# A change to a kernel

A Trainium2 kernel in raw Bass. Each change is traced through the code before it is run; then its result is given, and at the end why.

## The inputs

From the reference program:

~~~python
D_MODEL = 1024
BATCH = 1
SEQ = 256
DEPTH = 2
DEC_BATCH = 8
DEC_SEQ = 4
PAST_LEN = 2048
PAGE_SIZE = 128
N_MIXERS = 2
N_MLSTM_LAYERS = (DEPTH + 1) // 2
N_NSA_LAYERS = DEPTH // 2
NORM_EPS = 1e-6
M_HEADS = 8
M_DK = D_MODEL // 16
M_DV = D_MODEL // M_HEADS
M_CHUNK = 64
M_PROJ = 2 * M_HEADS * M_DK + 2 * M_HEADS * M_DV + 2 * M_HEADS
A_HEADS = 16
A_KV = 4
A_REP = A_HEADS // A_KV
A_DH = D_MODEL // A_HEADS
ROT_DIM = A_DH // 4
ROPE_THETA = 500000.0
CMP_STRIDE = 16
CMP_LEN = 2 * CMP_STRIDE
CMP_HID = A_DH
SEL_BLK = 64
N_SEL = 16
WINDOW = 512
SEL_QBLK = 64
WIN_QBLK = 128
A_QW = A_HEADS * A_DH
A_KVW = 3 * 2 * A_KV * A_DH
A_PROJ = A_QW + A_KVW + 3 * A_HEADS
ATTN_SCALE = A_DH ** -0.5
P_HEADS = 8
P_NKEYS = 128
P_EXPERTS = P_NKEYS * P_NKEYS
P_QDIM = 256
P_TOPK = 16
P_TOK_BLK = 256
kernel_name = 'hybrid_mlstm_nsa_peer_step'
~~~

## The kernel

This version passes the check below. Parts that the changes do not touch are left out, as marked.

~~~python
from contextlib import ExitStack
import numpy as np
import concourse.bass as bass
from concourse import mybir
F32 = mybir.dt.float32
I32 = mybir.dt.int32
U32 = mybir.dt.uint32
ALU = mybir.AluOpType
ACT = mybir.ActivationFunctionType
AX = mybir.AxisListType
P = 128
D = 1024
DC = D // P
# ... lines 14 to 17 left out
TILES = [(0, 128), (128, 128), (256, NDEC)]
NT = len(TILES)
# ... lines 20 to 32 left out
def constants():
# ... lines 34 to 42 left out
    put("ident", np.eye(P))
# ... lines 44 to 48 left out
    put("last", (i == P - 1)[:, None] * np.ones((1, P)))
# ... lines 50 to 75 left out
    put("stack32", [[float(p % NDEC == t) for t in range(NDEC)] for p in range(P)])
    head = ("tri", "tri_dec", "mask", "mask_dec", "sel_head", "last", "last_dec", "last_state", "seq_q", "seq_k",
# ... lines 78 to 85 left out
HEAD = ("tri", "tri_dec", "mask", "mask_dec", "sel_head", "last", "last_dec", "last_state", "seq_q", "seq_k",
# ... lines 87 to 124 left out
def norm_stage(nc, name, M, gain_b, gain_in, h):
    with Stage(nc, name) as st:
# ... lines 127 to 134 left out
        groups = [(t, g) for t in range(NT) for g in range(DC // 4)]
        with nc.Block() as block:
            @block.vector
            def _(dve):
                step = Chain(dve, vec)
                for t, (_, n) in enumerate(TILES):
# ... lines 141 to 145 left out
                for t, (_, n) in enumerate(TILES):
# ... lines 147 to 152 left out
            def _(pe):
                for k, (t, g) in enumerate(groups):
# ... lines 155 to 158 left out
                    for c in range(4):
                        mm = pe.transpose(tr[k % 4][:, c, 0:n], h[0:n, t, (4 * g + c) * P:(4 * g + c + 1) * P],
                                          M.ident[0:n, 0:n])
                    mm.then_inc(turned, 1)
            @block.scalar
            def _(act):
                for t, (_, n) in enumerate(TILES):
                    act.wait_ge(mean_ready, t + 1)
                    act.activation(ss[0:n, t:t + 1], ss[0:n, NT + t:NT + t + 1], ACT.Sqrt).then_inc(root_ready, 1)
                for k, (t, g) in enumerate(groups):
# ... lines 169 to 174 left out
def project_stage(nc, name, M, weight, jobs, gain, loads, keep, banks, beside):
    w_view = weight.rearrange("(c p) n -> p c n", p=P)
    with Stage(nc, name) as st:
# ... lines 178 to 181 left out
        def load(sp, j):
            col, n, _, _ = jobs[j]
            sp.dma_start(w[:, j % WRING, :, 0:n], w_view[:, :, col:col + n]).then_inc(w_in[j % WRING], 16)
# ... lines 185 to 195 left out
        for j, (col, n, kind, dst) in enumerate(jobs):
# ... lines 197 to 199 left out
        with nc.Block() as block:
# ... lines 201 to 209 left out
            def _(pe):
                for q, (j, k) in enumerate(outs):
# ... lines 212 to 229 left out
            def _(act):
                for q, (j, k) in enumerate(outs):
                    _, n, kind, dst = jobs[j]
                    place, func, scale = dst(k)
# ... lines 234 to 239 left out
                    act.activation(place, src, func, scale=scale).then_inc(stored, 1)
                    beside.act(act, q)
class GateChain:
# ... lines 243 to 248 left out
    def __init__(self, st, M, gates, bias, k_T, m_nat, m_T, loads_done):
        self.M, self.gates, self.bias, self.k_T, self.m_nat, self.m_T = M, gates, bias, k_T, m_nat, m_T
# ... lines 251 to 270 left out
        (self.vec, self.sca, self.az_ready, self.l_ready, self.mm, self.cp, self.arg_ready, self.w_ready, self.kn_mm,
         self.kn_cp, self.prep, self.biased, self.spread_out) = (st.sem(n) for n in (
             "g_vec", "g_sca", "az_ready", "l_ready", "gate_mm", "gate_cp", "arg_ready", "w_ready", "kn_mm", "kn_cp",
             "prep", "biased", "spread_out"))
        self.tri = [M.c("tri"), M.c("tri"), M.c("tri_dec")]
        self.last = [M.c("last"), M.c("last"), M.c("last_dec")]
    def turn(self, pe, t):
# ... lines 278 to 280 left out
        for c in range(4):
            mm = pe.transpose(self.ps[0:n, c * P:(c + 1) * P], self.k_T[:, c, t0:t0 + n], self.M.ident[:, :])
        mm.then_inc(self.kn_mm, 1)
    def product(self, pe, t, k):
        n, ps, ident = TILES[t][1], self.ps, self.M.ident
# ... lines 286 to 290 left out
        elif k == 1:
            mm = pe.transpose(ps[0:MH, 0:n], self.g[0:n, t, :], ident[0:n, 0:n])
        elif k == 2:
            mm = pe.transpose(ps[0:n, 0:MH], self.top_T[:, t, 0:n], ident[0:MH, 0:MH])
        elif k == 3:
            mm = pe.matmul(ps[0:n, 0:MH], self.last[t][0:n, 0:n], self.top[0:n, t, :], start=True, stop=True)
        elif k == 4:
            mm = pe.transpose(ps[0:MH, 0:n], self.m_all[0:n, t, :], ident[0:n, 0:n])
        elif k == 5:
            mm = pe.matmul(ps[0:n, 0:MH], self.last[t][0:n, 0:n], self.m_all[0:n, t, :], start=True, stop=True)
        else:
            pe.wait_ge(self.w_ready, t + 1)
            if t < 2:
                mm = pe.matmul(ps[:, 0:MH], self.M.c("last"), self.w_all[:, 0, t, :], start=True, stop=True)
# ... lines 305 to 316 left out
    def weights(self, act, t):
        n = TILES[t][1]
        act.wait_ge(self.arg_ready, t + 1)
        act.activation(self.w_all[0:n, :, t, :], self.arg[0:n, :, t, :], ACT.Exp).then_inc(self.w_ready, 1)
    def act(self, act, q):
        if q == self.TURN_AT:
            act.wait_ge(self.az_ready, 1)
            act.activation(self.z[:, 2], self.z[:, 1], ACT.Exp, scale=-1.0).then_inc(self.sca, 1)
# ... lines 325 to 328 left out
    def answer(self, dve, step, t, k):
# ... lines 330 to 336 left out
        elif k == 2:
# ... lines 338 to 348 left out
            if t:
                self.spread(dve, t)
# ... lines 351 to 363 left out
        elif k == 7:
# ... lines 365 to 368 left out
            dve.wait_ge(self.w_ready, t + 1)
# ... lines 370 to 373 left out
    def spread(self, dve, t):
        n = TILES[t][1]
        if t == 2:
            dve.wait_ge(self.biased, 2)
        dve.tensor_tensor(self.by_head[:, t % 2, :, 0:n], self.ntop_T[:, t, None, 0:n].to_broadcast([MH, MH, n]),
                          self.M.ident[0:MH, 0:MH, None].to_broadcast([MH, MH, n]), ALU.mult).then_inc(self.spread_out, 1)
    def dve(self, dve, stored):
# ... lines 381 to 395 left out
        for t, (t0, n) in enumerate(TILES):
# ... lines 397 to 404 left out
def mlstm_stage(nc, M, I, O, hid, w_out, w_out_in):
    with Stage(nc, "mx") as outer:
# ... lines 407 to 458 left out
        with Stage(nc, "mr") as st:
# ... lines 460 to 482 left out
            pooled, spread, gained, kws_ready = (st.sem(n) for n in ("pooled", "spread", "gained", "kws_ready"))
            cm = {n: M.c(n) for n in ("tri", "tri_dec", "mask", "mask_dec", "sel_head", "last", "last_dec",
# ... lines 485 to 487 left out
            with nc.Block() as block:
                @block.tensor
                def _(pe):
                    pe.wait_ge(loads_done, 16 * LOADS)
                    def biases(t, half):
# ... lines 493 to 500 left out
                        pe.matmul(out, M.ident[0:n, 0:n], mask[t][0:n, None, 0:n].to_broadcast([n, 4, n]), start=False,
                                  stop=True).then_inc(biased, 1)
                    biases(0, 0)
                    for t, (t0, n) in enumerate(TILES):
# ... lines 505 to 512 left out
                        if t == 2:
                            pe.wait_ge(spread, 1)
# ... lines 515 to 551 left out
                    pe.transpose(ps_a[0:5 * MH, 0:P], norm_cols[:], M.ident).then_inc(rows_turned, 1)
                @block.gpsimd
                def _(pool):
# ... lines 555 to 564 left out
                    pool.nop().then_inc(spread, 1)
                    pool.wait_ge(loads_done, 16 * LOADS)
                    for t, (_, n) in enumerate(TILES):
# ... lines 568 to 575 left out
                def carry_of(act, t, h):
# ... lines 577 to 579 left out
                    act.activation(carry[0:n, u % 2, :], ps_n[u % 2][0:n, 2 * P:2 * P + VW], ACT.Copy,
                                   scale=w_all[0:n, 0, t, h:h + 1]).then_inc(carried, 1)
                @block.scalar
                def _(act):
# ... lines 584 to 588 left out
                    for t, (t0, n) in enumerate(TILES):
# ... lines 590 to 608 left out
                def _(dve):
# ... lines 610 to 636 left out
                    def weigh(u):
                        n = TILES[u // MH][1]
                        dve.wait_ge(weighed, u + 1)
                        dve.wait_ge(scored, u + 1)
                        if u >= 2:
                            dve.wait_ge(summed, u - 1)
                        dve.tensor_tensor(PT[0:n, u % 2, 0:n], ps_s[u % 2][0:n, 0:n], W[0:n, u % 2, 0:n],
                                          ALU.mult).then_inc(probs, 1)
                    chain.spread(dve, 0)
                    chain.answer(dve, step, 0, GP)
                    for t, (t0, n) in enumerate(TILES):
                        if t + 1 < NT:
                            chain.answer(dve, step, t + 1, 0)
                        weigh(t * MH)
                        for h in range(MH):
                            u = t * MH + h
                            hp, hb = h // 2, 64 * (h % 2)
                            if h + 1 < MH:
                                weigh(u + 1)
# ... lines 656 to 720 left out
GRP = 4
RU, RV = 9, 9
COLS = [P, P, P // 4]
NCOL = sum(COLS)
COL0 = [0, P, 2 * P]
# ... lines 726 to 731 left out
SLOTS = 6
# ... lines 733 to 741 left out
def first_beat(slot):
    return 2 * slot + min(max(slot - BRISK[0], 0), BRISK[1] - BRISK[0]) + max(slot - DENSE, 0)
def beats_of(slot):
    return range(first_beat(slot), first_beat(slot + 1))
# ... lines 746 to 756 left out
def tick(clock, work, slot):
    for beat in beats_of(slot):
        clock.now = beat
        next(work, None)
# ... lines 761 to 774 left out
class Shared:
    def __init__(self, nc, st, M, I, O, h, idx, gate, quarter_idx, added):
        self.nc, self.M, self.I, self.O, self.h, self.idx, self.gate = nc, M, I, O, h, idx, gate
# ... lines 778 to 782 left out
        self.side = st.ps("side", [P, 4, 512])
        self.bank = [self.side[:, i] for i in range(4)]
# ... lines 785 to 828 left out
    def norm_turn(self, pe, i, t, g):
        n = TILES[t][1]
        pe.wait_ge(self.h_ready, i + 1)
        for c in range(4):
            mm = pe.transpose(self.bank[g][:, c * n:(c + 1) * n],
                              self.h[0:n, t, (4 * g + c) * P:(4 * g + c + 1) * P], self.M.ident[0:n, 0:n])
# ... lines 835 to 839 left out
class CachedBlocks:
    START = 38
    UNIT = 2 * CSTR
    TILES = 4
    def __init__(self, st, S, first, more):
        self.S, self.first = S, first
# ... lines 846 to 863 left out
        I = self.S.I
# ... lines 865 to 870 left out
        with self.S.nc.allow_non_contiguous_dma(reason="128 biases"):
# ... lines 872 to 886 left out
    def turn(self, pe, q):
# ... lines 888 to 893 left out
        for l in range(2):
            for a in range(2):
                mm = pe.transpose(self.bank[q % 4][:, (2 * l + a) * P:(2 * l + a + 1) * P], tile[:, k, l, c, a, :],
                                  self.S.M.ident)
# ... lines 898 to 947 left out
    def squash(self, act, b, c):
        act.wait_ge(self.pre_ready, 2 * b + c + 1)
        act.activation(self.hid[:, c, :, 0:N_CMP], self.pre[:, c, :, 0:N_CMP], ACT.Gelu, bias=self.b1[:, c:c + 1]
# ... lines 951 to 989 left out
NP_JOBS = [(AQW + br * 2 * GD, WB) for br in range(3)] + [(AQW + AKVW, 3 * AH), (0, WB), (WB, WB)]
NP_AT = [[0, 9, 18, 27, 29, 38], [0, 6, 12, 18, 20, 26]]
NP_LEN = [6, 6, 6, 2, 6, 6]
class Projection:
    def __init__(self, st, S):
        self.S = S
# ... lines 996 to 1011 left out
    def side(self, t):
        return 0 if t < 2 else 1
    def pe(self, pe, at, beat, t):
        S, s, n = self.S, t // 2, TILES[t][1]
        yield from S.norm_pe(pe, at, beat, 2 * t + 3, t)
        w0 = beat + 8
        for j, (_, cols) in enumerate(NP_JOBS):
# ... lines 1019 to 1034 left out
    def turn(self, pe, t, k):
        S, n = self.S, TILES[t][1]
# ... lines 1037 to 1042 left out
        for r in range(4):
# ... lines 1044 to 1047 left out
            mm = pe.transpose(S.bank[k % 2][:, r * n:(r + 1) * n], src, S.M.ident[0:n, 0:n])
        mm.then_inc(self.turned, 1)
    def act(self, act, at, beat, t):
        S, s, n, t0 = self.S, t // 2, TILES[t][1], TILES[t][0]
# ... lines 1052 to 1054 left out
        for j, (_, cols) in enumerate(NP_JOBS):
# ... lines 1056 to 1075 left out
    def copy(self, act, t, k):
        S, s, n, t0 = self.S, t // 2, TILES[t][1], TILES[t][0]
# ... lines 1078 to 1084 left out
        act.activation(dst, src, ACT.Copy, scale=ADH ** -0.5 if k < 2 else 1.0).then_inc(self.copied, 1)
    def rotate(self, dve, step, t, x):
# ... lines 1087 to 1092 left out
        for k, (a, b) in enumerate(((x1, cos), (x2, sin), (x2, cos), (x1, sin))):
# ... lines 1094 to 1102 left out
        S, s, n = self.S, t // 2, TILES[t][1]
# ... lines 1104 to 1118 left out
    def load(self, sp, t, k):
        w_in = self.S.I["nsa_w_in"][0].rearrange("(c p) n -> p c n", p=P)
        col, cols = NP_JOBS[k]
        sp.dma_start(self.ring[t // 2][:, k % 2, :, 0:cols], w_in[:, :, col:col + cols]).then_inc(self.S.w_in[k % 2], 16)
    def put_rows(self, sp, t, br):
        S, n, t0, O = self.S, TILES[t][1], TILES[t][0], self.S.O
# ... lines 1125 to 1138 left out
        S, n = self.S, TILES[t][1]
# ... lines 1140 to 1149 left out
class PromptWork:
    def __init__(self, st, S, proj):
        self.S, self.proj = S, proj
# ... lines 1153 to 1193 left out
    def compress_pe(self, pe, at, beat, t):
        S, n = self.S, 8 * (t + 1)
        for e in range(2):
# ... lines 1197 to 1201 left out
            for c in range(2):
                for kk in range(4):
                    for l in range(2):
                        for a in range(2):
                            at0 = (((c * 4 + kk) * 2 + l) * 2 + a) * n
                            mm = pe.transpose(S.bank[e][:, at0:at0 + n], tile[:, kk, l, c, a, :], S.M.ident[0:n, 0:n])
# ... lines 1208 to 1234 left out
    def compressed_pe(self, pe, at, beat, t):
        S, n = self.S, 8 * t + 7
        q_T, ident = self.proj.q_T[0], S.M.ident
# ... lines 1238 to 1245 left out
        for k in range(4):
# ... lines 1247 to 1251 left out
            for c in range(4):
                mm = pe.transpose(S.bank[1 + k % 2][0:n, c * P:(c + 1) * P], self.cs[:, 4 * k + c, 0:n], ident)
# ... lines 1254 to 1264 left out
    def scores(self, pe, t, u, half):
        S, nk = self.S, P * (t + 1)
# ... lines 1267 to 1273 left out
        s = S.side[:, 0:2].rearrange("p a b -> p (a b)")
        for r in range(AR) if t == 0 else (2 * half, 2 * half + 1):
            pe.matmul(s[:, r * nk:(r + 1) * nk], self.proj.q_T[0][d0:d0 + ADH, g // 2, r, :],
                      self.proj.k_T[d0:d0 + ADH, br - 1, g // 2, 0:nk], start=True, stop=False)
            mm = pe.matmul(s[:, (r + 1) * nk - P:(r + 1) * nk], S.M.ident, S.M.c("causal"), start=False, stop=True)
        if t == 0 or half == 1:
            mm.then_inc(self.scored, 1)
    def turn_e(self, pe, t, u, kt):
        S, nk = self.S, P * (t + 1)
# ... lines 1283 to 1286 left out
        for r in range(AR):
            mm = pe.transpose(S.bank[2][:, r * P:(r + 1) * P], self.e[:, r * nk + kt * P:r * nk + (kt + 1) * P],
                              S.M.ident)
        mm.then_inc(self.e_turned, 1)
    def values(self, pe, t, u):
        S = self.S
# ... lines 1293 to 1322 left out
    def out_pe(self, pe, at, beat, t):
        S = self.S
        for g in range(2):
            yield from at(beat + g)
            pe.wait_ge(self.stored, 8 * t + 8)
            for c in range(4):
                mm = pe.transpose(S.bank[g][:, c * P:(c + 1) * P], self.proj.q[:, (4 * g + c) * P:(4 * g + c + 1) * P],
                                  S.M.ident)
# ... lines 1331 to 1362 left out
    def compress_act(self, act, at, beat, t):
        S, n = self.S, 8 * (t + 1)
# ... lines 1365 to 1373 left out
        for c in range(2):
            act.activation(self.by_block(self.hid, n)[:, AG * c:AG * c + AG, 0:n - 1],
                           self.by_block(self.pre, n)[:, AG * c:AG * c + AG, 0:n - 1], ACT.Gelu,
# ... lines 1377 to 1383 left out
        S, n = self.S, 8 * (t + 1)
# ... lines 1385 to 1393 left out
        S, n = self.S, 8 * t + 7
# ... lines 1395 to 1403 left out
        S, n = self.S, 8 * t + 7
# ... lines 1405 to 1428 left out
    def exps(self, act, t, u):
        S, nk = self.S, P * (t + 1)
# ... lines 1431 to 1435 left out
        s = S.side[:, 0:2].rearrange("p a b -> p (a b)")
# ... lines 1437 to 1463 left out
    def maxima(self, dve, t, u):
        S, nk = self.S, P * (t + 1)
# ... lines 1466 to 1468 left out
        dve.tensor_reduce(self.nmax[:, u % 2], S.side[:, 0:2].rearrange("p a b -> p (a b)")[:, 0:AR * nk].rearrange(
# ... lines 1470 to 1497 left out
        S = self.S
# ... lines 1499 to 1511 left out
        S = self.S
# ... lines 1513 to 1525 left out
        S, proj, n = self.S, self.proj, 8 * (t + 1)
        I = S.I
# ... lines 1528 to 1537 left out
        with S.nc.allow_non_contiguous_dma(reason="128 biases"):
# ... lines 1539 to 1562 left out
class Ranks:
    def __init__(self, st, S):
        self.S = S
# ... lines 1566 to 1588 left out
    def top16(self, dve, values, top, index, groups, chunk):
        vec, n0 = self.vec[0], self.vec[1]
        self.vec[1] = n0 + 5 * groups
        for s in range(5):
            for k in range(groups):
                if s:
                    dve.wait_ge(vec, n0 + (s - 1) * groups + k + 1)
# ... lines 1596 to 1605 left out
        dve.wait_ge(vec, n0 + 5 * groups)
# ... lines 1607 to 1635 left out
    def gates(self, dve, r, n, col):
# ... lines 1637 to 1641 left out
        self.step(dve, dve.tensor_tensor(self.S.gate[:, col:col + n * PTOP].rearrange("p (h k) -> p h k", h=n), e, share,
                                         ALU.mult))
    def dve(self, dve, at, beat, r, n, scored, col, sc, chunk):
        yield from at(beat)
        b = beat
        for _ in self.rank(dve, r, n, scored, sc, chunk):
# ... lines 1648 to 1650 left out
        self.gates(dve, r, n, col)
# ... lines 1652 to 1654 left out
    def place(self, pool, at, beat, r, n, col, chunk):
# ... lines 1656 to 1672 left out
        step(pool.tensor_copy(self.S.idx[:, col:col + n * PTOP].rearrange("p (h k) -> p h k", h=n), part[:, 0, 0:n]))
        pool.nop().then_inc(self.placed, 1)
class RouteWork:
    def __init__(self, st, S, proj, ranks):
        self.S, self.proj, self.ranks = S, proj, ranks
# ... lines 1678 to 1686 left out
    def passes(self, beat, t):
        chunk = self.CHUNK[t]
        span = self.ranks.late(4, chunk) + 3
        return [(beat + self.RANK + span * m, LAYER0_RANKS + 2 * t + m, COL0[t] + 64 * m, chunk) for m in range(2)]
    def length(self, t):
        return self.RANK + 2 * self.ranks.late(4, self.CHUNK[t]) + 8
    def turn_keys(self, pe, k):
        S = self.S
# ... lines 1695 to 1699 left out
        for c in range(4):
            mm = pe.transpose(S.bank[k % 2][:, c * P:(c + 1) * P], self.keys[:, 4 * k + c, :], S.M.ident)
        mm.then_inc(self.keys_turned, 1)
    def pe(self, pe, at, beat, t):
        S = self.S
# ... lines 1705 to 1731 left out
        S = self.S
# ... lines 1733 to 1748 left out
        S = self.S
# ... lines 1750 to 1770 left out
        for first, r, _, chunk in self.passes(beat, t):
            yield from self.ranks.act(act, at, first, r, 4, chunk)
        S.leave(act, self.ranks.expd, LAYER0_RANKS + 2 * t + 2)
    def dve(self, dve, at, step, beat, t):
        S = self.S
# ... lines 1776 to 1778 left out
        for m, (first, r, col, chunk) in enumerate(self.passes(beat, t)):
            yield from self.ranks.dve(dve, at, first, r, 4, 2 * NJ + 1 + NJ * t + 2 * m + 2, col, self.ranks.sc, chunk)
    def pool(self, pool, at, beat, t):
        for first, r, col, chunk in self.passes(beat, t):
            yield from self.ranks.place(pool, at, first, r, 4, col, chunk)
        self.S.leave(pool, self.ranks.placed, LAYER0_RANKS + 2 * t + 2)
    def sync(self, sp, t):
        S, I = self.S, self.S.I
# ... lines 1787 to 1793 left out
class DecodeWork:
# ... lines 1795 to 1798 left out
        self.S, self.proj, self.ranks, self.M, self.I, self.h = S, proj, ranks, S.M, S.I, S.h
        self.beat = beat
# ... lines 1801 to 1855 left out
    def last(self, p):
        return PARTS[p][2] == (3 if PARTS[p][0] == 0 else 0)
    def news(self, p):
        return sum(self.last(i) for i in range(p + 1))
    def pool(self, pool, at):
        cached = self.I["cache_sel_kv"][0].rearrange("a (n l) c g d -> (a n) (l c g d)", l=PTOK)
        def load(p):
            _, u, q = PARTS[p]
            for b2 in range(2):
                slot = (2 * p + b2) % SLOTS
                pool.indirect_dma_start(self.rows[:, slot, :], None, cached, bass.IndirectOffsetOnAxis(
                    ap=self.S.quarter_idx[:, q, 2 * u + b2:2 * u + b2 + 1], axis=0)).then_inc(self.landed[slot], 16)
# ... lines 1868 to 1879 left out
    def blocks_pe(self, pe, at):
        S, M = self.S, self.M
        ps, ps_o = self.bank[0], self.bank[1]
        for u in range(4):
# ... lines 1884 to 1898 left out
            pe.transpose(self.bank[2][:, 0:P], self.p[:], M.ident).then_inc(self.b_turned, 1)
# ... lines 1900 to 1905 left out
    def turn(self, pe, p, k):
        e, b2, a = 4 * p + k, k // 2, k % 2
        slot = (2 * p + b2) % SLOTS
        if a == 0:
            if PARTS[p][0] == 0:
                pe.wait_ge(self.landed[slot], 16 * ((2 * p + b2) // SLOTS + 1))
            else:
                pe.wait_ge(self.window_in[slot], 16 * ((2 * (p - 16) + b2) // SLOTS + 1))
# ... lines 1914 to 1917 left out
        for l in range(PTOK):
            mm = pe.transpose(self.turn_bank[e % 2][:, l * P:(l + 1) * P], self.tiles[:, slot, l, 0, a * P:(a + 1) * P],
                              self.M.ident)
# ... lines 1921 to 1930 left out
        br, u, _ = PARTS[p]
# ... lines 1932 to 1937 left out
    def turn_e(self, pe, p):
        pe.wait_ge(self.expd, p + 1)
        s = self.s[:, p % 2, :]
        if self.last(p):
            if p:
                pe.wait_ge(self.extracted, p)
            pe.transpose(self.bank[3][0:NDEC, GD:GD + P], s[:, PROWS:PROWS + NDEC], self.M.ident)
        for l in range(PTOK):
            mm = pe.transpose(self.bank[2][:, l * P:(l + 1) * P], s[:, l * P:(l + 1) * P], self.M.ident)
        mm.then_inc(self.e_turned, 1)
    def values(self, pe, p, half):
        br, u, _ = PARTS[p]
# ... lines 1950 to 1953 left out
        end = self.last(p)
# ... lines 1955 to 1965 left out
    def parts_pe(self, pe, at):
        n, period = len(PARTS), self.PB
        for beat in range(self.PART0, self.PART0 + period * n + 18):
# ... lines 1969 to 1981 left out
            if r == 8 and self.last(p):
                self.new_keys(pe, p)
    def out_pe(self, pe, at):
        M = self.M
        yield from at(self.OUT)
        pe.wait_ge(self.mixed, 1)
        for c in range(DC):
            mm = pe.transpose(self.bank[0][:, c * NDEC:(c + 1) * NDEC], self.parts[:, 0, c * P:(c + 1) * P],
                              M.ident[0:NDEC, 0:NDEC])
# ... lines 1991 to 2002 left out
        M = self.M
# ... lines 2004 to 2044 left out
    def parts_act(self, act, at):
        n, period = len(PARTS), self.PB
        for beat in range(self.PART0, self.PART0 + period * n + 15):
# ... lines 2048 to 2052 left out
            if r == 0 and 0 <= q < n:
# ... lines 2054 to 2056 left out
                if self.last(q):
# ... lines 2058 to 2061 left out
            if r == 0 and 0 <= q < n and self.last(q) and PARTS[q][0] == 0:
# ... lines 2063 to 2065 left out
            if r == 0 and 0 <= q < n:
                act.wait_ge(self.maxed, q + 1)
                width = PROWS + (NDEC if self.last(q) else 0)
# ... lines 2069 to 2072 left out
        M, S, ranks = self.M, self.S, self.ranks
# ... lines 2074 to 2106 left out
        M = self.M
# ... lines 2108 to 2153 left out
    def mask(self, dve, p):
        br, u, _ = PARTS[p]
# ... lines 2156 to 2168 left out
        if self.last(p):
# ... lines 2170 to 2172 left out
    def maxima(self, dve, p):
        width = PROWS + (NDEC if self.last(p) else 0)
# ... lines 2175 to 2193 left out
        br, u, _ = PARTS[p]
# ... lines 2195 to 2209 left out
    def parts_dve(self, dve, at, step):
        n, period = len(PARTS), self.PB
        for beat in range(self.PART0, self.PART0 + period * n + 17):
# ... lines 2213 to 2222 left out
            if r == 2 and 0 <= q < n and self.last(q):
                self.join_scales(dve, step, q)
            if r == 4 and 0 <= q < n and self.last(q):
                self.join_parts(dve, step, q)
    def dve(self, dve, at, step):
        M, S = self.M, self.S
# ... lines 2229 to 2253 left out
    def sync(self, sp):
        S, I, proj = self.S, self.I, self.proj
# ... lines 2256 to 2261 left out
        def load_window(p):
            _, u, _ = PARTS[p]
            sp.wait_ge(self.summed, p - 2)
            for b2 in range(2):
                slot = (2 * p + b2) % SLOTS
                sp.dma_start(self.rows[:, slot, :], window[2 * u + b2].rearrange("(n l) c g d -> n (l c g d)", l=PTOK)
                             ).then_inc(self.window_in[slot], 16)
# ... lines 2269 to 2304 left out
class FirstRoute:
    def __init__(self, st, S, ranks, keys, u_ring, v_ring, more, acc, w_out_in, d_scores):
        self.S, self.ranks, self.w_out_in = S, ranks, w_out_in
# ... lines 2308 to 2325 left out
        S, I = self.S, self.S.I
# ... lines 2327 to 2331 left out
    def turn_hid(self, pe, t, g):
        S, n = self.S, TILES[t][1]
        chunks = range(4 * g, 4 * g + 4) if t < 2 else range(DC)
        bank = self.bank[2 * t + g]
        for k, c in enumerate(chunks):
            mm = pe.transpose(bank[:, k * n:(k + 1) * n], S.h[0:n, t, c * P:(c + 1) * P], S.M.ident[0:n, 0:n])
# ... lines 2338 to 2344 left out
    def turn_keys(self, pe, k):
        for c in range(4):
            mm = pe.transpose(self.bank[k % 2][:, c * P:(c + 1) * P], self.keys[:, 4 * k + c, :], self.S.M.ident)
# ... lines 2348 to 2378 left out
        S, sc_copied = self.S, self.ranks.sc_copied
# ... lines 2380 to 2479 left out
        S = self.S
# ... lines 2481 to 2498 left out
        for t in (1, 2):
            for g in range(2):
                t0, n = TILES[t]
                S.norm_copy(act, t, t, g, self.h_T[:, :, t0:t0 + n])
        self.ranks.softmax(act, 0, 4)
        act.wait_ge(self.added, 6)
    def act_rest(self, act):
        self.store_rest(act, 0)
        self.store(act, 3)
        for j in (2, 3):
            self.copy_scores(act, j)
        self.copy_scores_rest(act, 0)
        self.store_rest(act, 1)
        self.copy_scores_rest(act, 1)
    def side_act(self, act, at):
        S = self.S
        yield from at(8)
        self.store_rest(act, 2)
        yield from at(10)
        self.copy_scores_rest(act, 2)
        for j in range(1, 4):
            yield from at(10 + j)
            act.activation(S.h[NDEC * j:NDEC * j + NDEC, NT - 1, :], S.h[0:NDEC, NT - 1, :], ACT.Copy)
        yield from at(17)
        self.store_rest(act, 3)
        yield from at(19)
        self.copy_scores_rest(act, 3)
        act.activation(self.sc[4], self.bank[1].rearrange("p (c k) -> p c k", c=4), ACT.Copy
                       ).then_inc(self.ranks.sc_copied, 1)
        S.leave(act, self.ranks.sc_copied, 2 * NJ + 1)
    def add(self, dve, t):
        n = TILES[t][1]
        for a in range(2):
            dve.wait_ge(self.summed, 2 * t + a + 1)
            x = self.S.M.x[0:n, t, a * WB:(a + 1) * WB]
            dve.tensor_tensor(x, self.bank[(6, 2, 4)[t] + a][0:n, :], x, ALU.add).then_inc(self.added, 1)
        dve.wait_ge(self.added, 2 * t + 2)
    def dve(self, dve, step):
        S = self.S
        self.add(dve, 0)
        S.norm_square(dve, step, 0, 0)
        S.norm_scale(dve, step, 0, 0, self.gain)
        for k, _ in enumerate(self.ranks.rank(dve, 0, 4, 2, self.sc[0], 4)):
            if k == self.MIDDLE:
                for t in (1, 2):
                    self.add(dve, t)
                    S.norm_square(dve, step, t, t)
            if k == self.MIDDLE + 1:
                for t in (1, 2):
                    S.norm_scale(dve, step, t, t, self.gain)
        self.ranks.gates(dve, 0, 4, COL0[0])
    MIDDLE = 12
    PASSES = [(0, 4, COL0[0]), (1, 4, COL0[0] + 64), (2, 4, COL0[1]), (3, 4, COL0[1] + 64), (4, 2, COL0[2])]
    SCORED = [2, 4, 6, 8, 9]
    def beat(self, r):
        return 1 + 39 * (r - 1)
    def side_dve(self, dve, at):
        for r, n, col in self.PASSES[1:]:
            yield from self.ranks.dve(dve, at, self.beat(r), r, n, self.SCORED[r], col, self.sc[r], 2)
    def softmaxes(self, act, at):
        for r, n, col in self.PASSES[1:]:
            yield from self.ranks.act(act, at, self.beat(r), r, n, 2)
    def pool(self, pool):
        for _ in self.ranks.place(pool, now, 0, 0, 4, COL0[0], 2):
            pass
    def side_pool(self, pool, at):
        for r, n, col in self.PASSES[1:]:
            yield from self.ranks.place(pool, at, self.beat(r), r, n, col, 2)
class SideWork:
    def __init__(self, st, S, u_ring, v_ring, more, acc, w_out_in):
        self.S = S
        q_blk = st.sb("q_blk", [P, DEC_B, 2, 2 * AR * DEC_S])
        d_scores = inside(q_blk[:].rearrange("p b a j -> p (b a j)"), 0, [P, 4, P])
        self.proj = Projection(st, S)
        self.prompt = PromptWork(st, S, self.proj)
        self.ranks = Ranks(st, S)
        self.route = RouteWork(st, S, self.proj, self.ranks)
        keys = (self.route.keys_in, self.route.keys_turned, self.route.keys_copied)
        self.first = FirstRoute(st, S, self.ranks, keys, u_ring, v_ring, more, acc, w_out_in, d_scores)
        self.cached = CachedBlocks(st, S, self.first, [more[:, 0], more[:, 1]])
# ... lines 2579 to 2585 stand in the diff
        self.decode = DecodeWork(st, S, self.proj, self.ranks, max(beat, first_beat(DENSE)), q_blk, more[:, 0])
    def pool(self, pool, at):
        yield from together(self.first.side_pool(pool, at), self.cached.pool(pool, at))
        for t, (_, second) in enumerate(self.beats):
            yield from self.route.pool(pool, at, second, t)
        yield from self.decode.pool(pool, at)
    def pe(self, pe, at):
        yield from self.first.side_pe(pe, at)
        yield from self.cached.pe(pe, at)
        for t, (first, second) in enumerate(self.beats):
            yield from self.prompt.pe(pe, at, first, t)
            yield from self.route.pe(pe, at, second, t)
        yield from self.decode.pe(pe, at)
    def act(self, act, at):
        yield from together(in_turn(self.first.side_act(act, at), self.cached.act(act, at)),
                            self.first.softmaxes(act, at))
        for t, (first, second) in enumerate(self.beats):
            yield from self.prompt.act(act, at, first, t)
            yield from self.route.act(act, at, second, t)
        yield from self.decode.act(act, at)
    def dve(self, dve, at, step):
        S = self.S
        S.leave(dve, S.h_ready, 3)
        yield from together(self.first.side_dve(dve, at), self.cached.dve(dve, at))
        dve.wait_ge(self.ranks.placed, LAYER0_RANKS)
        S.leave(dve, self.cached.pre_ready, 2 * DEC_B)
        for t, (first, second) in enumerate(self.beats):
            yield from self.prompt.dve(dve, at, step, first, t)
            yield from self.route.dve(dve, at, step, second, t)
        yield from self.decode.dve(dve, at, step)
    def sync(self, sp):
        self.first.sync(sp)
        self.cached.load_weights(sp)
        for t in range(2):
            self.prompt.sync(sp, t, self.ranks, self.route, self.cached.turned)
            self.route.sync(sp, t)
        self.decode.sync(sp)
SHARES = ((0, (3,)), (160, (1, 3)), (300, (3,)), (398, (1, 3)), (488, ()), (582, (1, 3)), (782, ()), (846, (3,)),
          (960, (1, 2, 3)), (1164, ()), (1248, (1, 3)))
def share_of(slot):
    beat = beats_of(slot)[0]
    for first, some in reversed(SHARES):
        if beat >= first:
            return some
def weave_stage(nc, M, I, O, h, idx, gate, quarter_idx, u_ring, w_out_in):
    u_table = I["peer_u"].rearrange("l e d -> (l e) d")
    v_table = I["peer_v"].rearrange("l e d -> (l e) d")
    runs = [(layer, t) for layer in range(2) for t in range(NT)]
    groups = [(s, layer, t, COL0[t] + GRP * j, j == 0, j == COLS[t] // GRP - 1)
              for s, (layer, t) in enumerate(runs) for j in range(COLS[t] // GRP)]
    NGRP, NU = len(groups), len(groups) * GRP
# ... lines 2637 to 2643 stand in the diff
        dot = st.sb("dot", [P, 2, GRP])
        gelu = st.sb("gelu", [P, 2, GRP])
        w = st.sb("w", [P, 2, GRP])
        diag = st.sb("diag", [P, 2 * GRP, P])
        acc = st.ps("acc", [P, 2, 512])
        more = st.ps("more", [P, 2, 512])
        u_in = [st.sem(f"u_in{i}") for i in range(RU)]
        v_in = [st.sem(f"v_in{i}") for i in range(RV)]
        dotted, gelu_ready, w_ready = (st.sem(n) for n in ("dotted", "gelu_ready", "w_ready"))
        folded = st.sem("folded")
        diag_ready, applied, added = (st.sem(n) for n in ("diag_ready", "applied", "added"))
        work = SideWork(st, Shared(nc, st, M, I, O, h, idx, gate, quarter_idx, added),
                        u_ring, v_ring, more, acc, w_out_in)
        with nc.Block() as block:
            @block.sync
            def _(sp):
                work.sync(sp)
            @block.gpsimd
            def _(pool):
                clock = Clock()
                side = work.pool(pool, clock.at)
                def load_u(i):
                    _, layer, _, col, _, _ = groups[i // GRP]
                    col += i % GRP
                    if i >= RU:
                        pool.wait_ge(dotted, i - RU + 1)
                    pool.indirect_dma_start(u[:, i % RU, :], None, u_table,
                                            bass.IndirectOffsetOnAxis(ap=idx[:, col:col + 1], axis=0),
                                            element_offset=layer * PK * PK * D).then_inc(u_in[i % RU], 16)
                def load_v(i):
                    _, layer, _, col, _, _ = groups[i // GRP]
                    col += i % GRP
                    if i == 0:
                        pool.wait_ge(work.first.projected, 5)
                    if i == RV - 1:
                        pool.wait_ge(work.first.scored, NJ)
                    if i >= RV:
                        if shared[i - RV]:
                            pool.wait_ge(folded, on_dve[i - RV + 1])
                        else:
                            pool.wait_ge(applied, on_pe[i - RV + 1])
                    pool.indirect_dma_start(vrow[:, i % RV, :], None, v_table,
                                            bass.IndirectOffsetOnAxis(ap=idx[:, col:col + 1], axis=0),
                                            element_offset=layer * PK * PK * D).then_inc(v_in[i % RV], 16)
                work.first.pool(pool)
                pool.wait_ge(work.first.summed, 6)
                for i in range(NU + LAG):
                    if i < NU:
                        load_u(i)
                    if i >= LAG:
                        load_v(i - LAG)
                    if i >= RU:
                        tick(clock, side, i - RU)
            @block.vector
            def _(dve):
                clock = Clock()
                step = Chain(dve, work.vec)
                work.first.dve(dve, step)
                side = work.dve(dve, clock.at, step)
                def weigh(g):
                    s, _, _, col, first, _ = groups[g]
# ... lines 2705 to 2710 stand in the diff
                        for k in range(GRP):
                            fold(g - 1, k)
                    if first and s:
                        collect(s - 1, g)
                def fold(g, k):
                    t, i = groups[g][2], GRP * g + k
                    if not shared[i]:
                        return
                    n = on_dve[i]
                    dve.wait_ge(v_in[i % RV], 16 * (i // RV + 1))
                    if n:
                        dve.wait_ge(folded, n)
                    dve.scalar_tensor_tensor(out=M.x[:, t, :], in0=vrow[:, i % RV, :], scalar=w[:, g % 2, k:k + 1],
                                             in1=M.x[:, t, :], op0=ALU.mult, op1=ALU.add).then_inc(folded, 1)
                def collect(s, g):
                    t = runs[s][1]
                    n = TILES[t][1]
                    if t < 2:
                        dve.wait_ge(folded, on_dve[GRP * g])
                    dve.wait_ge(applied, on_pe[GRP * g])
                    dve.tensor_tensor(M.x[0:n, t, :].rearrange("p (a b) -> p a b", a=2), acc[0:n],
# ... lines 2732 to 2738 stand in the diff
                        dve.wait_ge(u_in[i % RU], 16 * (i // RU + 1))
                        if g >= 2 and k == 0:
                            dve.wait_ge(gelu_ready, g - 1)
                        if first and k == 0:
                            dve.wait_ge(work.S.h_ready, (1, 2, 3, 5, 7, 9)[s])
                            if s == 2:
                                dve.wait_ge(work.ranks.sc_copied, 2 * NJ + 1)
                            if s == 5:
# ... lines 2747 to 2755 stand in the diff
                collect(len(runs) - 1, NGRP)
            @block.scalar
            def _(act):
                clock = Clock()
                side = work.act(act, clock.at)
                work.first.act(act)
# ... lines 2762 to 2788 stand in the diff
                    if first and s:
                        pe.wait_ge(added, s)
                    for k in range(GRP):
                        i = GRP * g + k
                        if not shared[i]:
                            q = on_pe[i]
                            pe.wait_ge(diag_ready, q + 1)
                            pe.wait_ge(v_in[i % RV], 16 * (i // RV + 1))
                            for a in range(2):
                                mm = pe.matmul(acc[0:n, a, :], diag[:, q % (2 * GRP), 0:n],
                                               vrow[:, i % RV, a * 512:a * 512 + 512],
# ... lines 2800 to 2806 stand in the diff
        self.h_T = None
        self.const = stack.enter_context(nc.sbuf_tensor("const", [P, CONST.shape[1] - HEAD_COLS], F32))
        self.head = None
        self.ident = view(self.const, "ident")
    def c(self, name, rows=None):
        return view(self.head if name in HEAD else self.const, name, rows)
def load_stage(nc, M, I, quarter_idx):
    with Stage(nc, "ld") as st:
        pages = st.sb("pages", [NPAGE, DEC_B], I32)
        pages_f = st.sb("pages_f", [NPAGE, DEC_B])
        row_f = st.sb("row_f", [P, DEC_B])
        ps_rows = st.ps("ps_rows", [P, DEC_B])
        pages_in, pages_ready, rows_ready, vec = (st.sem(n) for n in ("pages_in", "pages_ready", "rows_ready", "vec"))
        loaded = st.sem("loaded")
        cleared = st.sem("cleared")
        with nc.Block() as block:
            @block.vector
            def _(dve):
                dve.memset(M.x[:, NT - 1, :], 0.0).then_inc(cleared, 1)
                step = Chain(dve, vec)
                dve.wait_ge(pages_in, 16)
                dve.tensor_copy(pages_f[:], pages[:]).then_inc(pages_ready, 1)
                dve.wait_ge(rows_ready, 1)
                step(dve.scalar_tensor_tensor(out=row_f[:], in0=ps_rows[:], scalar=float(PAGE // CSTR),
                                              in1=M.c("pos16"), op0=ALU.mult, op1=ALU.add))
                for e in range(4):
                    step(dve.tensor_scalar(quarter_idx[:, e, :], row_f[:], 4.0, float(e), ALU.mult, ALU.add))
            @block.scalar
            def _(act):
                with nc.allow_non_contiguous_dma(reason="128 page numbers"):
                    act.dma_start(pages[:], I["page_table"].rearrange("b k -> k b")).then_inc(pages_in, 16)
            @block.tensor
            def _(pe):
                pe.wait_ge(pages_ready, 1)
                pe.wait_ge(loaded, 64)
                pe.matmul(ps_rows[:], M.c("page_rep"), pages_f[:], start=True, stop=True).then_inc(rows_ready, 1)
            @block.sync
            def _(sp):
                sp.dma_start(M.x[:, 0:2, :], I["x_prompt"][0].rearrange("(t p) d -> p t d", p=P)).then_inc(loaded, 16)
                sp.wait_ge(cleared, 1)
                sp.dma_start(M.x[0:NDEC, 2, :], I["x_sample"].rearrange("b s d -> (b s) d")).then_inc(loaded, 16)
                sp.dma_start(M.const[:], I["const"][:, HEAD_COLS:]).then_inc(loaded, 16)
                sp.dma_start(M.head[:], I["const"][:, 0:HEAD_COLS]).then_inc(loaded, 16)
                sp.wait_ge(loaded, 64)
def final_stage(nc, M, I, O):
    with Stage(nc, "fi") as st:
        gain_b = st.sb("gain", [P, D])
        y = st.sb("y", [P, NT, D])
        sq = st.sb("sq", [P, 2, D])
        ss = st.sb("ss", [P, 3, NT])
        gain_in, vec, mean_ready, root_ready, y_ready, saved = (
            st.sem(n) for n in ("gain_in", "vec", "mean_ready", "root_ready", "y_ready", "saved"))
        with nc.Block() as block:
            @block.sync
            def _(sp):
                sp.dma_start(gain_b[:], I["norm_final"].partition_broadcast(P)).then_inc(gain_in, 16)
                for t, (t0, n) in enumerate(TILES):
                    sp.wait_ge(y_ready, t + 1)
                    out = O["y_p"][0, t0:t0 + n] if t < 2 else O["y_s"].rearrange("b s d -> (b s) d")
                    sp.dma_start(out, y[0:n, t, :]).then_inc(saved, 16)
                sp.wait_ge(saved, 16 * NT)
            @block.scalar
            def _(act):
                for t, (_, n) in enumerate(TILES):
                    act.wait_ge(mean_ready, t + 1)
                    act.activation(ss[0:n, 0, t:t + 1], ss[0:n, 1, t:t + 1], ACT.Sqrt).then_inc(root_ready, 1)
            @block.vector
            def _(dve):
                step = Chain(dve, vec)
                for t, (_, n) in enumerate(TILES):
                    step(dve.tensor_tensor_reduce(sq[0:n, t % 2, :], M.x[0:n, t, :], M.x[0:n, t, :], 1.0, 0.0,
                                                  ALU.mult, ALU.add, ss[0:n, 0, t:t + 1]))
                    dve.tensor_scalar(ss[0:n, 1, t:t + 1], ss[0:n, 0, t:t + 1], 1.0 / D, EPS,
                                      ALU.mult, ALU.add).then_inc(mean_ready, 1)
                dve.wait_ge(gain_in, 16)
                for t, (_, n) in enumerate(TILES):
                    dve.wait_ge(root_ready, t + 1)
                    step(dve.reciprocal(ss[0:n, 2, t:t + 1], ss[0:n, 0, t:t + 1]))
                    dve.scalar_tensor_tensor(out=y[0:n, t, :], in0=M.x[0:n, t, :], scalar=ss[0:n, 2, t:t + 1],
                                             in1=gain_b[0:n, :], op0=ALU.mult, op1=ALU.mult).then_inc(y_ready, 1)
def program(nc, I, O):
    with ExitStack() as stack:
        M = Memory(nc, stack)
# ... lines 2890 to 2915 left out
    arrays, I, O = {}, {}, {}
# ... lines 2917 to 2919 left out
        I[name] = nc.dram_tensor(f"in_{name}_dram", a.shape, mybir.dt.from_np(a.dtype), kind="ExternalInput").ap()
# ... lines 2921 to 2925 left out
~~~

## The check

Each version is built for the chip and then run in the instruction-level simulator with its race detector on. The run must end, and the outputs must be finite and agree with the reference within bounds. A version can fail by a data race, a semaphore race, a deadlock, NaN or inf, wrong values, a read of memory that it has not written, or a refusal by the build. The simulator fills memory that was never written with NaN and refuses most reads of bytes that still belong to an earlier tile. The race detector takes semaphore waits and drains, with what follows from them, as order. Queue order serves between TensorE's matmuls and transposes, except in the row-tile case below; on another engine it does not order a compute instruction's write after an earlier compute instruction's read, whatever the distance. It also counts as data races, when nothing orders them, two engines on one PSUM bank and 32-partition quadrant, reads included; two matmuls from different row tiles of one tiling mode into one bank and quadrant; and two Pool instructions in which different Q7 cores both read or both write the same 16 partitions, the cores being counted from each operand's start partition. A wait on an engine's compute instruction covers its earlier compute instructions. Most reads of SBUF or PSUM bytes last written under another tensor's name are refused, padding included.

## Change 1, to the kernel above

~~~diff
--- before.py
+++ after.py
@@ -2579,7 +2579,7 @@
         self.vec = st.sem("side_vec")
         self.beats, beat = [], 0
         for t in range(2):
-            beat = max(beat, first_beat(COL0[t] + P + GRP) + 4)
+            beat = max(beat, first_beat(COL0[t] + P + 2 * GRP) + 4)
             self.beats.append((beat, beat + self.prompt.length(t) + 2))
             beat = self.beats[t][1] + self.route.length(t) + 8
         assert self.beats[0][0] >= self.cached.START + DEC_B * self.cached.UNIT + 10
@@ -2637,7 +2637,7 @@
     shared = [groups[i // GRP][2] < 2 and i % GRP in share_of(i - i % GRP) for i in range(NU)]
     on_pe = [i - sum(shared[0:i]) for i in range(NU + 1)]
     on_dve = [sum(shared[0:i]) for i in range(NU + 1)]
-    LAG = 6
+    LAG = 10
     with Stage(nc, "g") as st:
         v_ring = st.sb("vrow", [P, RV * D])
         u, vrow = inside(u_ring, 0, [P, RU, D]), inside(v_ring, 0, [P, RV, D])
@@ -2705,6 +2705,8 @@
                     dve.wait_ge(gelu_ready, g + 1)
                     if g >= 2:
                         dve.wait_ge(diag_ready, on_pe[GRP * (g - 1)])
+                        if on_dve[GRP * (g - 1)]:
+                            dve.wait_ge(folded, on_dve[GRP * (g - 1)])
                     dve.tensor_tensor(w[:, g % 2, :], gelu[:, g % 2, :], gate[:, col:col + GRP], ALU.mult
                                       ).then_inc(w_ready, 1)
                     if g:
@@ -2732,7 +2734,7 @@
                                       M.x[0:n, t, :].rearrange("p (a b) -> p a b", a=2), ALU.add).then_inc(added, 1)
                 for g, (s, _, t, col, first, last) in enumerate(groups):
                     if first and g:
-                        weigh(g - 1)
+                        weigh(g - 2)
                     for k in range(GRP):
                         i = GRP * g + k
                         row = u[:, i % RU, :]
@@ -2747,9 +2749,10 @@
                                 dve.wait_ge(work.decode.packed, 3)
                         dve.tensor_tensor_reduce(row, row, h[:, t, :], 1.0, 0.0, ALU.mult, ALU.add,
                                                  dot[:, g % 2, k:k + 1]).then_inc(dotted, 1)
-                        if g and k == 0 and not first:
-                            weigh(g - 1)
+                        if g >= 2 and k == 0 and not first:
+                            weigh(g - 2)
                         tick(clock, side, i)
+                weigh(NGRP - 2)
                 weigh(NGRP - 1)
                 for k in range(GRP):
                     fold(NGRP - 1, k)
@@ -2762,27 +2765,31 @@
                 work.first.act_rest(act)
                 for slot in range(GRP):
                     tick(clock, side, slot)
-                for g, (s, _, t, col, first, last) in enumerate(groups):
-                    base = M.ident if t < 2 else M.c("stack32")
-                    n = TILES[t][1]
-                    act.wait_ge(dotted, GRP * (g + 1))
-                    act.activation(gelu[:, g % 2, :], dot[:, g % 2, :], ACT.Gelu).then_inc(gelu_ready, 1)
-                    act.wait_ge(w_ready, g + 1)
+                def spread(i):
+                    t = groups[i // GRP][2]
+                    base, n, q = M.ident if t < 2 else M.c("stack32"), TILES[t][1], on_pe[i]
+                    if q >= 2 * GRP:
+                        act.wait_ge(applied, q - 2 * GRP + 1)
+                    act.activation(diag[:, q % (2 * GRP), 0:n], base, ACT.Copy,
+                                   scale=w[:, i // GRP % 2, i % GRP:i % GRP + 1]).then_inc(diag_ready, 1)
+                for g in range(NGRP + 1):
+                    if g < NGRP:
+                        s, _, _, _, _, last = groups[g]
+                        act.wait_ge(dotted, GRP * (g + 1))
+                        act.activation(gelu[:, g % 2, :], dot[:, g % 2, :], ACT.Gelu).then_inc(gelu_ready, 1)
+                    if g:
+                        act.wait_ge(w_ready, g)
                     for k in range(GRP):
                         i = GRP * g + k
-                        if not shared[i]:
-                            q = on_pe[i]
-                            if q >= 2 * GRP:
-                                act.wait_ge(applied, q - 2 * GRP + 1)
-                            act.activation(diag[:, q % (2 * GRP), 0:n], base, ACT.Copy, scale=w[:, g % 2, k:k + 1]
-                                           ).then_inc(diag_ready, 1)
+                        if g and not shared[i - GRP]:
+                            spread(i - GRP)
                         tick(clock, side, i + GRP)
             @block.tensor
             def _(pe):
                 clock = Clock()
                 work.first.pe(pe)
                 side = work.pe(pe, clock.at)
-                for slot in range(GRP + 1):
+                for slot in range(2 * GRP + 1):
                     tick(clock, side, slot)
                 for g, (s, _, t, col, first, last) in enumerate(groups):
                     n = TILES[t][1]
@@ -2800,7 +2807,7 @@
                                                start=first and on_pe[i] == on_pe[GRP * g],
                                                stop=last and all(shared[i + 1:GRP * g + GRP]))
                             mm.then_inc(applied, 1)
-                        tick(clock, side, i + GRP + 1)
+                        tick(clock, side, i + 2 * GRP + 1)
 class Memory:
     def __init__(self, nc, stack):
         self.x = stack.enter_context(nc.sbuf_tensor("x", [P, NT, D], F32))
~~~

### Trace

1. The hunks in order.
- `SideWork.__init__`: the start beat of each prompt tile moves from `COL0[t] + P + GRP` to `COL0[t] + P + 2 * GRP`.
- `LAG` goes from 6 to 10. This moves `load_v` and touches `vrow`, `v_in` and the reads of `idx`.
- `weigh` gains a wait on `folded`.
- The DVE loop calls `weigh(g - 2)` instead of `weigh(g - 1)`, with two calls at the tail.
- The ACT loop runs `NGRP + 1` trips. `gelu(g)` comes first, then the diagonals of group g-1 through `spread`.
- PE side ticks shift from `i + GRP + 1` to `i + 2 * GRP + 1`, with nine leading ticks.

2. Sizes. `COLS` is 128, 128, 32, so a layer has 32 + 32 + 8 = 72 groups, NGRP is 144 and NU is 576. Runs start at g = 0, 32, 64, 72, 104, 136.

3. Start beat. The collect of run 0 sits in `weigh(32)`, now called at g = 34 after k = 0, which is slot 136, before `tick(136)`. The new expression for t = 0 is first_beat(136) + 4. For t = 1, `weigh(64)` runs at g = 66, slot 264, and the expression gives 264. Both match. Prompt and route lengths are left out, so the margin to the `h_ready` waits at slots 288 and 416 cannot be totalled.

4. LAG. Is `vrow` still recycled safely? `load_v(i)` waits for the use of i-9 through `folded` or `applied`, unchanged. Deadlock test: DVE at i = 4g+3 needs `load_u(4g+3)`, queued behind `load_v(4g-8)`, which needs row 4g-17 consumed. `weigh(g-2)` has folded through 4g-9. For a PE row, group g-5 was weighed at g-3. Neither loops. `load_v(0)` and `load_v(8)` keep their waits and only come later.

5. Can the fold find its row? `weigh(G)` folds rows up to 4G-1 after dot 4G+8. `load_v(4G-1)` is at pool trip 4G+9, where `load_u` wants `dotted >= 4G+1`. DVE has at least 4G+8, so the row arrives.

6. `dot` and `gelu`. DVE waits `gelu_ready >= g-1` before rewriting `dot[:, g%2]`, as required. `gelu(g)` overwrites what `weigh(g-2)` read. ACT waited `w_ready >= g-1` on its previous trip, so that read is complete.

7. ACT and DVE waiting on each other. Trip 0: `gelu(0)` with `dotted >= 4`, no `w_ready`. Trip 1: `gelu(1)`, then `w_ready >= 1`, from `weigh(0)` at g = 2 after k = 0. That call needs `gelu_ready >= 1`, and the dot before it the same; both are met. Trip g waits for `weigh(g-1)`, issued at g+1, which needs `gelu_ready >= g` and the diagonals of group g-3, spread on ACT trip g-2. Last: trip 143 waits `w_ready >= 143` from `weigh(142)`; `weigh(143)` needs gelu 143 and the diagonals of group 141. Trip 144 spreads group 143. No cycle.

8. Reuse of `w`. `weigh(g)` overwrites the w of g-2. Its readers are ACT (`diag_ready >= on_pe[4(g-1)]`) and the folds of group g-2, issued in `weigh(g-1)`. The added `folded` wait covers the latter, and all those folds are already issued.

9. Does `fold(g-1)` read w after `weigh(g-1)` has finished writing? The Trainium skill's VectorE page says the drain does not make a read after write on that engine safe. Formerly `gelu_ready >= g+1` implied `w_ready >= g`; now it implies only g-1. The folds carry `dve.wait_ge(folded, n)`: when group g-2 has a shared row, its fold was issued after w(g-1), so the wait covers the write. That holds wherever sharing continues.

10. Where sharing starts, that chain is missing. Group 0 has n = 0. The write is in `weigh(0)` before tick 8, the fold in `weigh(1)` at slot 12. Between them lie DVE ticks 8 to 11, at least eight beats of `first.side_dve`, whose `top16` waits on `vec` for the instruction `groups` back. Such a wait on an instruction issued after the write covers it. The restarts at beats 582, 846 and 1248 also have four slots of side work between; its details are left out, though `Chain` waits and cross-engine waits are frequent there. This remains the thinnest order.

11. Collect and `acc`. `collect(0, 34's weigh)` waits `applied >= on_pe[128]`. The group 31 diagonals are on ACT trip 32, `w_ready >= 32` from `weigh(31)` at g = 33, and `load_v(127)` is at pool trip 137 wanting `dotted >= 129` while DVE has 137. PE's first matmul of run 1 waits `added >= 1`. No cycle. Folds through group 31 precede the collect within `weigh(32)`.

12. Side clocks. Matmul j follows PE ticks up to j+8, formerly j+4. `spread(j)` follows ACT ticks up to j+7, formerly j+3. `weigh` follows DVE ticks four slots later. `load_v(j)` follows pool tick j, formerly j-4. All four moved by four slots, so the relative distances hold.

13. The diagonal ring: `spread` waits `applied >= q-7` for slot q % 8, the former rule. Gate columns of tile 0 are read until slot 132, and the side rewrites them only after the prompt work that begins after slot 136.

14. Weighing. The waits and counts shift consistently, and the new reuse hazard on `w` has its added wait. The riskiest access is the first fold after an unshared stretch, reading `w`; it is closed by `wait_ge(folded, n)` in steady state and by the side work's `vec` waits at the start. A pass is forecast, with a data race at a sharing restart as the main alternative.

Verdict before the run: it passes the check (chance of passing: 66 in 100).

### Result

The version failed with a data race.

~~~text
RaceCondition: Single-core race (core 0)
READ(g_w) without proper synchronization with prior op WRITE(g_w) which is DVE instruction #2828, but this READ is only synchronized with DVE instructions through #2825.
Prior Instruction I-11850 : DVE TensorTensor wait:S[g_folded]>=187 out=[dt.float32@g_w_set:[[8, 128], [1, 4]]] in=[dt.float32@g_gelu_set:[[8, 128], [1, 4]], dt.float32@f_gate_set+240:[[288, 128], [1, 4]]] op=AluOpType.mult  update:S[g_w_ready]++1
Current Instruction I-11866 : DVE TensorScalarPtr wait:S[g_folded]>=187 out=[dt.float32@x_set+1024:[[3072, 128], [1, 1024]]] in=[dt.float32@g_vrow_set+7168:[[9216, 128], [1, 1024]], dt.float32@g_w_set+1:[[8, 128], [1, 1]], dt.float32@x_set+1024:[[3072, 128], [1, 1024]]] op0=AluOpType.mult reverse0=False op1=AluOpType.add reverse1=False apply_transpose=False is_tensor_scalar_addr=False is_scalar_tensor_tensor=True is_tensor_tensor_scan=False negate_second_output=False  update:S[g_folded]++1
~~~

## Trying a fix

Steps 9 and 10 isolate it. #2828 writes `w` for group 132 (`gate` +240); row 529's fold (`w` +1, `vrow` +7168) repeats `folded` 187, reaching #2825: the side work assumed sufficient supplies nothing later. Calling `weigh(g - 2)` lost the implied order. Every `fold` needs its own group's `w_ready` count.

~~~diff
--- before.py
+++ after.py
@@ -2720,4 +2720,5 @@
                         return
                     n = on_dve[i]
+                    dve.wait_ge(w_ready, g + 1)
                     dve.wait_ge(v_in[i % RV], 16 * (i // RV + 1))
                     if n:
~~~

`fold` receives its own group as `g`, so `w_ready >= g + 1` covers exactly the write of the column it reads, at every sharing restart and in the tail. That write was issued earlier on the same queue and itself needs no later fold, so no cycle arises. No count or buffer changes. The remaining risk is a second fault hidden by the first, likely in the left-out side work, whose beats moved with the prompt start. Chance of passing: 78 in 100.

The patched version passed the check.

The pass confirms that `w_ready` supplies the missing order in the simulator; it was not run on a chip. The patch cures the fault and gives up nothing of the change. "repeats `folded` 187, reaching #2825" is false: fold 187 precedes dots 533 to 536, so is #2823 or earlier. "Every `fold` needs" is too wide: step 9's chain covers steady sharing. "Calling `weigh(g - 2)` lost" names only half of the trigger: moving `gelu(g)` ahead of `w_ready` is the other half.

## Why change 1 failed

In the passing kernel, ACT waited `w_ready >= g` before `gelu(g)`, so `gelu_ready >= g + 1` protected `fold(g - 1)`. The changed ACT loop runs `gelu(g)` before it waits `w_ready >= g`, so the fold of row 529, at the restart in group 132, had no wait that covered the write of its own `w`. The check takes semaphore waits as order there, and queue distance does not serve.

The Trainium skill's VectorE page says a same-engine read after write is unsafe when consecutive, but that one intervening Vector operation removes it. Here dots 537 to 540 and the next `w` multiply intervene, so probably only the checker objects.

The trace in hindsight. Step 10 went wrong. It named the exact place, a sharing restart ("The restarts at beats 582, 846 and 1248"), and then closed it with "`Chain` waits and cross-engine waits are frequent there". That assumed that some side wait covers a DVE instruction issued after the `w` write; no printed line shows one at those restarts.

Counting the remaining printed waits (`u_in`, `v_in`, `gelu_ready`, `diag_ready`) for a restart shows that each ends before the write, which left a race as the forecast on printed lines. The patched version depends on no side wait for this order.

Step 14 repeated the assumption as "closed by" the `vec` waits. The other counts recomputed, in steps 4 to 9 and 12, hold.

To carry over. When a software pipeline is deepened by a group, recompute which producer count each surviving wait still implies. Do it separately for groups that follow a stretch with no work of the kind whose semaphore carries the order.
